# A change to a kernel

A Trainium2 kernel in Tile. Each change is traced through the code before it is run; then its result is given, and at the end why.

## The inputs

From the reference program:

~~~python
D_MODEL = 1024
BATCH = 1
SEQ = 2048
DEPTH = 1
DEC_BATCH = 1
DEC_SEQ = 32
PAST_LEN = 128
CHUNK = 64
HEAD_DIM = 64
N_HEADS_A = 4
N_HEADS_B = 8
WIDTH_A = N_HEADS_A * 2 * HEAD_DIM
WIDTH_B = N_HEADS_B * HEAD_DIM
MIX_WIDTH = WIDTH_A + WIDTH_B
IN_COLS = 3 * WIDTH_A + 3 * WIDTH_B
D_FF = 4 * D_MODEL
D_PLE = 256
N_BUCKETS = 32
MAX_DISTANCE = 128
BAND_CHUNKS = 8
WINDOW_B = BAND_CHUNKS * CHUNK
BAND_LEN = WINDOW_B + CHUNK
REL_CLIP = 128
Q_BLOCK = 128
EPS = 1e-6
SUBLN_EPS = 1e-5
NEG = -1e30
kernel_name = "hymba_diff_band_stream_step"
_drawn_inputs = setup_inputs
def setup_inputs(seed: int = 0) -> dict:
    key = jax.random.key(seed)
    ks = jax.random.split(key, 32)
    f32 = jnp.float32
    nrm = lambda k, shape, s: jax.random.normal(k, shape, f32) * s
    cache_b_len = min(WINDOW_B, PAST_LEN)
    return {
        "x_prompt": nrm(ks[0], (BATCH, SEQ, D_MODEL), 1.0),
        "x_sample": nrm(ks[1], (DEC_BATCH, DEC_SEQ, D_MODEL), 1.0),
        "cache_a_k": nrm(ks[2], (DEPTH, DEC_BATCH, PAST_LEN, N_HEADS_A, 2, HEAD_DIM), 1.0),
        "cache_a_v": nrm(ks[3], (DEPTH, DEC_BATCH, PAST_LEN, N_HEADS_A, 2 * HEAD_DIM), 1.0),
        "cache_b_k": nrm(ks[4], (DEPTH, DEC_BATCH, cache_b_len, N_HEADS_B, HEAD_DIM), 1.0),
        "cache_b_v": nrm(ks[5], (DEPTH, DEC_BATCH, cache_b_len, N_HEADS_B, HEAD_DIM), 1.0),
        "p_prompt": nrm(ks[6], (DEPTH, BATCH, SEQ, D_PLE), 1.0),
        "p_sample": nrm(ks[7], (DEPTH, DEC_BATCH, DEC_SEQ, D_PLE), 1.0),
        "t5_table": nrm(ks[8], (N_BUCKETS, N_HEADS_A), 0.5),
        "g_attn": 1.0 + nrm(ks[9], (DEPTH, D_MODEL), 0.02),
        "w_in": nrm(ks[10], (DEPTH, D_MODEL, IN_COLS), D_MODEL ** -0.5),
        "lambda_q1": nrm(ks[11], (DEPTH, HEAD_DIM), 0.1),
        "lambda_k1": nrm(ks[12], (DEPTH, HEAD_DIM), 0.1),
        "lambda_q2": nrm(ks[13], (DEPTH, HEAD_DIM), 0.1),
        "lambda_k2": nrm(ks[14], (DEPTH, HEAD_DIM), 0.1),
        "subln_g": 1.0 + nrm(ks[15], (DEPTH, 2 * HEAD_DIM), 0.02),
        "band_table": nrm(ks[16], (DEPTH, 2 * REL_CLIP + 1, N_HEADS_B), 0.5),
        "out_norm_b": 1.0 + nrm(ks[17], (DEPTH, WIDTH_B), 0.02),
        "w_out": nrm(ks[18], (DEPTH, MIX_WIDTH, D_MODEL), MIX_WIDTH ** -0.5),
        "g_mlp": 1.0 + nrm(ks[19], (DEPTH, D_MODEL), 0.02),
        "w_up": nrm(ks[20], (DEPTH, D_MODEL, D_FF), D_MODEL ** -0.5),
        "w_down": nrm(ks[21], (DEPTH, D_FF, D_MODEL), D_FF ** -0.5),
        "w_ple_gate": nrm(ks[22], (DEPTH, D_MODEL, D_MODEL), D_MODEL ** -0.5),
        "w_ple_proj": nrm(ks[23], (DEPTH, D_PLE, D_MODEL), D_PLE ** -0.5),
        "g_final": 1.0 + nrm(ks[24], (D_MODEL,), 0.02),
    }
def setup_inputs(seed=0):
    import zlib
    import numpy as np
    out = dict(_drawn_inputs(seed))
    spreads = {}
    factors = {'lambda_k2': 3.428,
     'subln_g': 6.488,
     'out_norm_b': 5.487,
     'g_mlp': 3.777,
     'g_final': 2.847}
    for name, (base, spread) in spreads.items():
        noise = np.random.default_rng([zlib.crc32(name.encode()), seed]).standard_normal(out[name].shape)
        drawn = base * np.exp(spread * noise) if base else spread * noise
        out[name] = __import__('jax').numpy.asarray(drawn.astype(out[name].dtype))
    for name, factor in factors.items():
        out[name] = (out[name] * factor).astype(out[name].dtype)
    return out
~~~

## The kernel

This version passes the check below. Parts that the changes do not touch are left out, as marked.

~~~python
import math
from contextlib import ExitStack
from itertools import chain, islice
import numpy as np
import concourse.bacc as bacc
import concourse.bass as bass
import concourse.tile as tile
from concourse import mybir
from concourse.bass_utils import run_bass_kernel_spmd
from concourse.masks import make_identity
F32 = mybir.dt.float32
F32R = mybir.dt.float32r
AF = mybir.ActivationFunctionType
ALU = mybir.AluOpType
AX = mybir.AxisListType
PSUM = bass.MemoryType.PSUM
P = 128
D = 1024
SP = 2048
SS = 32
T = SP + SS
PAST = 128
KC = SP + PAST + SS
HD = 64
DFF = 4096
DPLE = 256
NEG = -1e30
EPS = 1e-6
SUBLN_EPS = 1e-5
LAM_INIT = 0.8 - 0.6 * math.exp(-0.3 * 0)
BLK = 544
SUBS = {
    0: [(0, 512)],
    1: [(0, 512)],
    2: [(0, 512)],
    3: [(0, 272), (272, 272)],
}
BN = {0: 512, 1: 512, 2: 512, 3: 544}
HALVES = [(0, 1), (2, 3)]
def toks(b):
    out = []
    for i in range(4):
        out.append((i * P, P))
    if b == 3:
        out.append((512, SS))
    return out
def t5_bucket(rel):
    n = abs(rel)
    b = n if n < 8 else 8 + sum(n >= t for t in (12, 16, 23, 32, 46, 64, 91))
    return b + (16 if rel > 0 else 0)
def onehots():
    oa = np.zeros((32, 384), np.float32)
    for d in range(383):
        oa[t5_bucket(d - 255), d] = 1.0
    ob = np.zeros((P, 2, 768), np.float32)
    for d in range(767):
        i = max(d - 639, -128) + 128
        ob[i % P, i // P, d] = 1.0
    return oa, ob
MM = 2
GS = 3
OW = 1
KBW = 1184
JA0 = [(0, 1), (2, 3)]
JA1 = [(4, 5), (6, 7, 8)]
JB = [(0, 1), (2, 3), (4, 5), (6, 7, 8)]
ONP = (28, 1, 6)
ONQ = (8, 1, 1)
PW = 272
O1, O2, O3 = 3, 5, 3
def drain(gen):
    for _ in gen:
        pass
def weave2(main, sides, at):
    n = 0
    for _ in main:
        for i, side in enumerate(sides):
            if n in (at[0] + i * at[1], at[0] + i * at[1] + at[2]):
                next(side, None)
        n += 1
    for side in sides:
        drain(side)
def weave(main, side, step, i=0, n=1):
    for _ in main:
        if i % step == 0:
            for _ in range(n):
                next(side, None)
        i += 1
    drain(side)
class Rings:
    def __init__(self, *rings):
        self.rings, self.i = rings, 0
    def tile(self, *args, **kw):
        pool, kw["tag"] = self.rings[self.i % len(self.rings)]
        self.i += 1
        return pool.tile(*args, **kw)
class Lean:
    def __init__(self, pool, cap):
        self.pool, self.cap = pool, cap
    def tile(self, *args, bufs=1, **kw):
        return self.pool.tile(*args, bufs=max(bufs - self.cap, 1), **kw)
class Parts:
    def __init__(self, tiles, per):
        self.tiles, self.per = tiles, per
    def __getitem__(self, idx):
        k = idx[1]
        return self.tiles[k // self.per][(idx[0], k % self.per) + tuple(idx[2:])]
class Sized:
    def __init__(self, pool, aw, whole=False):
        self.pool, self.aw, self.whole = pool, aw, whole
    def tile(self, *args, **kw):
        return self.pool.tile(*args, **kw)
class Even:
    whole = False
    def __init__(self, pool, aw):
        self.pool, self.aw, self.n = pool, aw, 0
    def tile(self, shape, dt, tag, name):
        w = shape[1]
        t = self.pool.tile([P, 576], dt, tag=tag, name=name)
        o = 32 if w > 512 else 64 - 64 * (self.n % 2)
        self.n += 1
        return t[:, o : o + w]
class Kern:
    def __init__(self, tc, a):
        self.tc = tc
        self.nc = tc.nc
        self.a = a
        self.nt = 3
        self.pieces = None
        self.spaced = None
    def dma(self, dst, src):
        if dst.dtype == F32R:
            dst = dst.bitcast(F32)
        if src.dtype == F32R:
            src = src.bitcast(F32)
        return self.nc.sync.dma_start(dst, src)
    def pool_tt(self, out, a, b, op):
        nc = self.nc
        if len(out.shape) == 2:
            n = out.shape[1]
            m = -(-n // PW)
            for i in range(m):
                sl = slice(n * i // m, n * (i + 1) // m)
                nc.gpsimd.tensor_tensor(out[:, sl], a[:, sl], b[:, sl], op=op)
            return
        k, n = out.shape[1:]
        if n > PW:
            for i in range(k):
                self.pool_tt(out[:, i], a[:, i], b[:, i], op)
            return
        s = PW // n
        for i in range(0, k, s):
            sl = slice(i, min(i + s, k))
            nc.gpsimd.tensor_tensor(out[:, sl], a[:, sl], b[:, sl], op=op)
    def split(self, hi, lo, raw, hi_eng="act", lo_eng="pool"):
        nc = self.nc
        if hi_eng == "act":
            nc.scalar.activation(hi, raw, AF.Copy)
        else:
            nc.vector.tensor_copy(hi, raw)
        if lo_eng == "pool":
            self.pool_tt(lo, raw, hi.bitcast(F32), ALU.subtract)
        else:
            nc.vector.tensor_tensor(lo, raw, hi.bitcast(F32), op=ALU.subtract)
    def wunit(self, src, shape, hi_eng="act", lo_eng="pool", pool=None):
        nc = self.nc
        if pool is None:
            raw = self.rawp.tile([P] + shape, F32, bufs=2, name="wr")
        else:
            raw = pool.tile([P] + shape, F32, tag="wr0", bufs=4, name="wr0")
        self.dma(raw, src)
        if self.pieces is not None:
            n = shape[0] // 2
            parts = []
            for x in range(2):
                parts.append(self.piece([n] + shape[1:]))
                self.split(*parts[x], raw[:, n * x : n * x + n], hi_eng, lo_eng)
            return tuple(Parts([p[i] for p in parts], n) for i in range(2))
        if pool is None:
            o = 48 if shape == [4, 256] else 0
            hi, lo = [
                self.wp.tile([P, 1152], F32R, tag=x, bufs=3, name=x)[:, o : o + 1024].rearrange(
                    "p (k c) -> p k c", c=shape[1]
                )
                for x in ("wh", "wl")
            ]
        else:
            hi = pool.tile([P] + shape, F32R, tag="wh0", bufs=4, name="wh0")
            lo = pool.tile([P] + shape, F32R, tag="wl0", bufs=4, name="wl0")
        self.split(hi, lo, raw, hi_eng, lo_eng)
        return hi, lo
    def piece(self, shape):
        return [r.tile([P] + shape, F32R, name="piece") for r in self.pieces]
    def mm3(self, ps, terms, start=True, stop=True):
        nc = self.nc
        n = len(terms)
        for i, (lh, ll, rh, rl) in enumerate(terms):
            nc.tensor.matmul(ps, lh, rh, start=start and i == 0, stop=False)
            nc.tensor.matmul(ps, lh, rl, start=False, stop=False)
            nc.tensor.matmul(ps, ll, rh, start=False, stop=stop and i == n - 1)
    def rsqrt(self, pool, src, n, scale, eps, eng, tag="rs", np_=P, bufs=None, out=None, vtag=None):
        nc = self.nc
        v = pool.tile([P, n], F32, tag=vtag or tag + "v", bufs=bufs, name="rsv")[:np_]
        nc.scalar.activation(v, src, AF.Copy, scale=scale, bias=eps)
        y0 = pool.tile([P, n], F32, tag=tag + "y", bufs=bufs, name="rsy")[:np_]
        nc.scalar.activation(y0, v, AF.Ln)
        nc.scalar.activation(y0, y0, AF.Exp, scale=-0.5)
        eng.tensor_tensor(v, v, y0, op=ALU.mult)
        eng.tensor_tensor(v, v, y0, op=ALU.mult)
        eng.tensor_scalar(v, v, -0.5, 1.5, op0=ALU.mult, op1=ALU.add)
        out = y0 if out is None else out
        eng.tensor_tensor(out, y0, v, op=ALU.mult)
        return out
    def xsrc(self, t0, n):
        a = self.a
        if t0 < SP:
            return a["x_prompt"][0, t0 : t0 + n, :]
        return a["x_sample"][0, t0 - SP : t0 - SP + n, :]
    def consts(self, cp):
        nc, a = self.nc, self.a
        self.ident = cp.tile([P, P], F32, name="ident")
        make_identity(nc, self.ident)
        ones = cp.tile([P, P], F32, name="ones")
        nc.gpsimd.memset(ones, 1.0)
        self.ones = cp.tile([P, P], F32R, name="ones_r")
        nc.vector.tensor_copy(self.ones, ones)
        def cols(name, ap, k):
            t = cp.tile([P, k], F32, name=name)
            self.dma(t, ap)
            return t
        self.g_attn = cols("g_attn_s", a["g_attn"], 8)
        self.rcol = cp.tile([P, 17], F32, name="rcol")
    def gains(self, cp):
        nc, a = self.nc, self.a
        def cols(name, ap, k):
            t = cp.tile([P, k], F32, name=name)
            self.dma(t, ap)
            return t
        self.g_mlp = cols("g_mlp_s", a["g_mlp"], 8)
        self.g_final = cols("g_final_s", a["g_final"], 8)
        self.g_b = cols("g_b_s", a["out_norm_b"], 4)
        self.g_sub = cols("g_sub_s", a["subln_g"], 1)
        nc.vector.tensor_scalar(self.g_sub, self.g_sub, 1.0 - LAM_INIT, None, op0=ALU.mult)
    def lam(self, cp, wk):
        nc, a = self.nc, self.a
        lv = wk.tile([P, 4, HD], F32, name="lv")
        for i, n in enumerate(("lambda_q1", "lambda_k1", "lambda_q2", "lambda_k2")):
            self.dma(lv[:, i], a[n].broadcast_to([P, HD]))
        pr = wk.tile([P, 2, HD], F32, name="lpr")
        nc.vector.tensor_tensor(pr[:, 0], lv[:, 0], lv[:, 1], op=ALU.mult)
        nc.vector.tensor_tensor(pr[:, 1], lv[:, 2], lv[:, 3], op=ALU.mult)
        s = wk.tile([P, 2], F32, name="lsum")
        nc.vector.tensor_reduce(s, pr, axis=AX.X, op=ALU.add)
        e = wk.tile([P, 2], F32, name="lexp")
        nc.scalar.activation(e, s, AF.Exp)
        self.nlam = cp.tile([P, 1], F32, name="nlam")
        nc.vector.tensor_tensor(self.nlam, e[:, 1:2], e[:, 0:1], op=ALU.subtract)
        nc.vector.tensor_scalar(self.nlam, self.nlam, -LAM_INIT, None, op0=ALU.add)
    def biases(self, wk, ps):
        nc, a = self.nc, self.a
        oa = wk.tile([32, 384], F32, name="oa")
        self.dma(oa, a["onehot_a"])
        ob = wk.tile([P, 2, 768], F32, name="ob")
        self.dma(ob, a["onehot_b"])
        ta = wk.tile([32, 4], F32, name="ta")
        self.dma(ta, a["t5_table"])
        tb = wk.tile([P, 2, 8], F32, name="tb")
        self.dma(tb, a["band_table"][0, 0:256].rearrange("(c p) h -> p c h", p=P))
        pa = ps.tile([P, 512], F32, tag="tp", name="pa")
        nc.tensor.matmul(pa[:4, :384], ta, oa, start=True, stop=True)
        va = wk.tile([4, 384], F32, name="va_row")
        nc.vector.tensor_copy(va, pa[:4, :384])
        nc.vector.tensor_scalar(va, va, va[:, 0:1], None, op0=ALU.subtract)
        vb = wk.tile([8, 768], F32, name="vb_row")
        for c0, n in ((0, 512), (512, 256)):
            pb = ps.tile([P, 512], F32, tag="tp", name="pb")
# ... lines 277 to 293 left out
    def dram(self, shape, dt, name):
        return self.dp.tile(shape, dt, name=name)
    def bias_a(self, pool, h):
        nc = self.nc
        t = pool.tile([P, 512], F32, tag="ba", bufs=1, name="ba")
        src = self.dba[h, 127 : 127 + P * 383].rearrange("(p c) -> p c", c=383)[:, :256]
        self.dma(t[:, 256:512], src)
        nc.gpsimd.memset(t[:, 0:256], 0.0)
        nc.gpsimd.memset(t[0:64, 448:512], NEG)
        return t
    def bias_b(self, pool, h):
        nc = self.nc
        t = pool.tile([P, 640], F32, tag="bb", bufs=2, name="bb")
        src = self.dbb[h, 127 : 127 + P * 767].rearrange("(p c) -> p c", c=767)[:, :640]
        self.dma(t, src)
        nc.gpsimd.memset(t[0:64, 576:640], NEG)
        nc.gpsimd.memset(t[64:128, 0:64], NEG)
        return t
    def scratch(self):
        self.xT = self.a["x_t"]
        self.pT = self.a["p_t"]
        self.qS = self.dram([8, 2, 64, 9, 2, 256], F32, "qS")
        self.kS = self.dram([8, 2, P, KC], F32, "kS")
        self.vS = [self.dram([KC, D], F32, "vSa"), self.dram([KC, D], F32, "vSb")]
        self.oT = self.dram([P, 8, T], F32, "oT")
        self.hS = self.dram([P, 8, T], F32, "hS")
        self.rS = self.dram([P, T], F32, "rS")
        self.rB = self.dram([P, T], F32, "rB")
    def actpair(self, b):
        n = BN[b]
        tiles = [self.act.tile([P, 8 * BLK], F32R, tag="act", name=x) for x in ("aH", "aL")]
        return [t[:, : 8 * n].rearrange("p (k c) -> p k c", c=n) for t in tiles]
    def rows(self, b, sg):
        self.rb[b] = sg.tile([P, BLK], F32, tag="rbt", bufs=3, name="rbt")
    def prep(self, b, acts, pp, mm, tag, first=None):
# ... lines 329 to 331 left out
        for i, (c0, n) in enumerate(toks(b)):
            t0 = 512 * b + c0
            xt = pp.tile([P, 8, P], F32, tag="xt", name="xt")
# ... lines 335 to 349 left out
            x = pp.tile([P, D], F32, tag="x", name="x")
            self.dma(x[:n], self.xsrc(t0, n))
            st = pp.tile([P, 1], F32, tag="st", name="st")
# ... lines 353 to 355 left out
            def spread(r=r, c0=c0, n=n):
                nc.tensor.transpose(rp[:, c0 % 512 : c0 % 512 + n], r.broadcast_to([n, P]), self.ident[:n, :n])
            late.append(spread)
            yield
        rp = mm.tile([P, 512], F32, tag=tag, name="rp")
# ... lines 361 to 363 left out
        if b == 3:
            rp = mm.tile([P, 512], F32, tag=tag, name="rp")
            late[4]()
            nc.scalar.activation(self.rb[b][:, 512 : 512 + SS], rp[:, :SS], AF.Copy)
    def ktok(self, b):
        if b < 3:
            return [(0, 512 * b, 512)]
        return [(0, 512 * b, 512), (512, SP + PAST, SS)]
    def vunits(self, grp, c, **kw):
        return [self.wunit(self.a["w_v"][4 * i + 2 * grp + c], [4, 256], **kw) for i in range(2)]
    def vwide(self, b, i, u, acts, sg, mm):
# ... lines 375 to 378 left out
        ps = mm.tile([P, 512], F32, tag="mm", name="vps")
# ... lines 380 to 386 left out
        raw = sg.tile([P, 512], F32, tag="vraw0", bufs=2, name="vraw")
        nc.scalar.activation(raw, ps, AF.Copy, scale=self.rcol[:, 4 * b + i : 4 * b + i + 1])
        hl = sg.tile([P, 4, 2, P], F32R, tag="vhl0", bufs=2, name="vhl")
# ... lines 390 to 392 left out
    def vtile(self, b, i, grp, c, u, acts, sg, mm):
# ... lines 394 to 399 left out
        ps = mm.tile([P, 512], F32, tag="mm", name="vps")
# ... lines 401 to 407 left out
        raw = sg.tile([P, 256], F32, tag="vraw", bufs=2, name="vraw")
        nc.scalar.activation(raw[:n], ps[:n, :256], AF.Copy, scale=self.rcol[:n, 4 * b + i : 4 * b + i + 1])
        hl = sg.tile([P, 256 // dv, 2, dv], F32R, tag="vhl", bufs=2, name="vhl")
# ... lines 411 to 423 left out
    def proj(self, half, grp, acts, sg, mm, vs=range(2), gs=range(4)):
# ... lines 425 to 432 left out
        for g in gs:
            gi = 4 * grp + g
            for kind in range(2):
                wh, wl = self.wunit(a["w_qk"][8 * grp + 4 * kind + g], [8, P])
                for b in half:
                    aH, aL = acts[b]
                    hi = sg.tile([P, BLK], F32R, tag="qh", bufs=2, name="qh")
                    lo = sg.tile([P, BLK], F32R, tag="ql", bufs=2, name="ql")
                    if kind == 1:
                        raw = sg.tile([P, BLK], F32, tag="kr", bufs=2, name="kr")
                    for s0, n in SUBS[b]:
                        ps = mm.tile([P, 512], F32, tag="mm", name="qps")
# ... lines 445 to 483 left out
    def caches(self, sg, tp):
        nc, a = self.nc, self.a
        for grp in range(2):
# ... lines 487 to 489 left out
            tf = sg.tile([P, BLK], F32, tag="kr", bufs=2, name="ckr")[:, :512]
            self.dma(tf, ck)
            hi = sg.tile([P, BLK], F32R, tag="qh", bufs=2, name="ckh")[:, :512]
            lo = sg.tile([P, BLK], F32R, tag="ql", bufs=2, name="ckl")[:, :512]
# ... lines 494 to 500 left out
            for c in range(2):
                raw = sg.tile([P, 256], F32, tag="vraw", bufs=2, name="cvr")
                self.dma(raw, cv[:, 256 * c : 256 * c + 256])
                hl = sg.tile([P, nh // 2, 2, dv], F32R, tag="vhl", bufs=2, name="cvhl")
# ... lines 505 to 525 left out
    def attn_a(self, js, pool, ps_s, ps_t, ps_o):
# ... lines 527 to 530 left out
        for g in range(4):
            q = self.queries(g, js[0], pool)
            kts = [self.kpool.tile([P, 2, 1024], F32R, tag="ka", bufs=2, name="ka") for _ in range(0, nk, 1024)]
            if last:
                ks = pool.tile([P, 2, PAST + SS], F32R, tag="ks", bufs=1, name="ks")
# ... lines 536 to 550 left out
    def queries(self, g, j, pool):
        if j is None:
            q = pool.tile([P, 2, 2, SS], F32R, tag="qs", bufs=1, name="qs")
        else:
            q = self.qpool.tile([P, 2, 2, 256], F32R, tag="q", bufs=2, name="q")
        self.load_q(q, g, (0, 1), j)
        return q
    def attn_a_pair(self, g, j, ka, ba, pool, ps_s, ps_t, ps_o, late, first=None):
# ... lines 559 to 568 left out
        for qi, t in enumerate(tiles):
# ... lines 570 to 582 left out
            e = [
                pool.tile([P, 2048 if not self.small else 1024], F32, tag=f"e{m}", bufs=2, name="e")
                for m in range(2)
            ]
            mx = pool.tile([P, 2, 4], F32, tag="mx", bufs=2, name="mx")
            nm = pool.tile([P, 2], F32, tag="nm", bufs=2, name="nm")
            z = pool.tile([P, 2], F32, tag="z", bufs=2, name="z")
            c = pool.tile([P, 2], F32, tag="c", bufs=2, name="c")
            for m in range(2):
                for bi, (k0, n, near) in enumerate(blocks):
                    s = ps_s.tile([P, 512], F32, tag="s", name="s")[:nr, :n]
# ... lines 594 to 602 left out
                    dst = e[m][:nr, k0 - kb : k0 - kb + n]
                    top = mx[:nr, m, bi : bi + 1]
                    if near is None:
                        nc.vector.tensor_scalar(dst, s, 0.0, -3e38, op0=ALU.add, op1=ALU.max, accum_out=top)
                    else:
                        nc.vector.tensor_tensor_reduce(
                            dst, s, ba[:nr, near : near + n], 1.0, -3e38, ALU.add, ALU.max, top
                        )
                nmx = nm[:nr, m : m + 1]
# ... lines 612 to 629 left out
        o = ps_o.tile([P, 512], F32, tag="o", name="o")
        for c0 in range(0, len(kts), 4):
            ch = kts[c0 : c0 + 4]
            v = pool.tile([P, 4, 2, P], F32R, tag="v", bufs=2, name="v")
# ... lines 634 to 649 left out
            if fresh:
                self.spaced = pool
                pool.tile([P, 48], F32, tag="gap0", bufs=1, name="gap")
            pH = pool.tile([P, 4, 256], F32R, tag="pH", bufs=2, name="pH")
            pL = pool.tile([P, 4, 256], F32R, tag="pL", bufs=2, name="pL")
            if fresh:
                pool.tile([P, 80], F32, tag="gap1", bufs=1, name="gap")
            for qi, w in enumerate(ws):
# ... lines 658 to 661 left out
                tp = ps_t.tile([P, 4, P], F32, tag="tp", name="tpp")
# ... lines 663 to 680 left out
        os_ = pool.tile([P, 256], F32, tag="os", bufs=2, name="os")[:, :nq]
        nc.scalar.activation(os_, o[:, :nq], AF.Copy)
        sq = pool.tile([P, 256], F32, tag="sq", bufs=1, name="sq")[:, :nq]
        nc.gpsimd.tensor_tensor(sq, os_, os_, op=ALU.mult)
        sh = pool.tile([P, 256], F32R, tag="sh", bufs=1, name="sh")[:, :nq]
        sl_ = pool.tile([P, 256], F32R, tag="sl", bufs=1, name="sl")[:, :nq]
        self.split(sh, sl_, sq, "dve", "pool")
        ss = ps_o.tile([P, 512], F32, tag="o", name="ss")[:, :nq]
# ... lines 689 to 695 left out
    def attn_b(self, js, pool, ps_s, ps_t, ps_o):
# ... lines 697 to 701 left out
        def step(first):
            ins = first()
            if late:
                with self.tc.issue_after(ins):
                    late.pop(0)()
        for h in range(8):
            gi, m = 4 + h // 2, h % 2
            bb = self.bias_b(pool, h)
            kt = pool.tile([P, KBW], F32R, tag="kb", bufs=2, name="kbt")
            for hl in range(2):
                self.dma(kt[64 * hl : 64 * hl + 64, : ke - kb], self.kS[gi, hl, 64 * m : 64 * m + 64, kb:ke])
            q = pool.tile([P, 2, 2, 256], F32R, tag="q", bufs=2, name="q")
            self.load_q(q, gi, (m,), js[0], 2)
            qs = [q[:, 0], q[:, 1]]
            if last:
                qn = pool.tile([P, 1, 2, SS], F32R, tag="qn", bufs=1, name="qn")
                self.load_q(qn, gi, (m,), None)
                qs.append(qn[:, 0])
            tt = pool.tile([64, BLK], F32, tag="t1", bufs=2, name="t1")
            nv = (ke - kb) // P
            v = pool.tile([P, KBW // P + 1, P], F32R, tag="vb", bufs=2, name="vbt")
# ... lines 723 to 739 left out
    def then(self, f, g):
        def both():
            f()
            g()
        return both
    def attn_b_pair(self, h, j, kt, v, kb, bb, q, t1, pool, ps_s, ps_t, ps_o, step, late):
# ... lines 746 to 754 left out
        for qi, t in enumerate(tiles):
# ... lines 756 to 770 left out
            def first(qi=qi, nr=nr, k0=k0, n=n, b0=b0, nb=nb, w=w, held=held):
                e = pool.tile([P, 640], F32, tag="e", bufs=4, name="eb")[:nr, :n]
                st = pool.tile([P, 5], F32, tag="st", bufs=4, name="stb")[:nr]
                held.append(e)
                for i in range(nb):
                    s = ps_s.tile([P, 512], F32, tag="s", name="sb")[:nr, :w]
# ... lines 777 to 790 left out
            def second(qi=qi, nr=nr, kts=kts, held=held, end=t is tiles[-1]):
                if qi == 0:
                    fresh = pool is not self.spaced
                    if fresh:
                        self.spaced = pool
                        pool.tile([P, 96], F32, tag="gap0", bufs=1, name="gap")
                    px.append(pool.tile([P, 6, 2, 256], F32R, tag="p", bufs=2, name="pb"))
                    if fresh:
                        pool.tile([P, 32], F32, tag="gap1", bufs=1, name="gap")
                p = px[0]
                e = held[0]
                for x0 in range(0, len(kts), 4):
                    ch = kts[x0 : x0 + 4]
                    tp = ps_t.tile([P, 4, P], F32, tag="tp", name="tpb")
# ... lines 805 to 819 left out
    def attn_b_out(self, samp, nq, spans, kfirst, kb, v, p, t1, ps_o):
        nc = self.nc
        o = ps_o.tile([P, 512], F32, tag="o", name="ob").rearrange("p (i c) -> p i c", i=2)
# ... lines 823 to 839 left out
    def raw_o(self, wk, k, t0, n):
        t = wk.tile([P, BLK], F32, tag="tmp", bufs=self.nt, name="oraw")[:, :n]
        self.dma(t, self.oT[:, k, t0 : t0 + n])
        return t
    def onorm(self, b, wk, ps, tag, dst, out=None, room=None):
        nc = self.nc
        n, t0 = BN[b], 512 * b
        if room is None:
            sq = wk.tile([P, BLK], F32, tag="acc", bufs=2, name="sqacc")[:, :n]
        else:
            room, sq = room
            sq = sq.tile([P, sq.aw], F32, tag="u", name="sqacc")[:, :n]
            room = room.tile([P, 8, n], F32, tag="h", name="oraws")[:, :4]
# ... lines 853 to 861 left out
    def oload(self, b, wk, up, out, r=None):
        nc = self.nc
        n, t0 = BN[b], 512 * b
        if isinstance(up, tuple):
            oact = up[0].tile([P, 8, n], F32R, tag="h", name="oact")
            oact = [
                [oact[:, k] for k in range(8)],
                [up[1].tile([P, up[1].aw], F32R, tag="u", name="ou") for _ in range(8)],
            ]
        elif up.whole:
            oact = [up.tile([P, 8, up.aw], F32R, tag="act", name="oact") for _ in range(2)]
            oact = [[t[:, k, :n] for k in range(8)] for t in oact]
        else:
            oact = [[up.tile([P, n], F32R, tag="u", name="ou") for k in range(8)] for _ in range(2)]
        out[b] = oact
        for k in range(8):
            if k == 4 and r is not None:
                r = r.pop()
            elif k == 4:
                r = wk.tile([P, BLK], F32, tag="r", bufs=2, name="rb")[:, :n]
# ... lines 882 to 889 left out
    def outproj(self, b, wk, oact, ps, acc):
        nc, a = self.nc, self.a
        n, t0 = BN[b], 512 * b
        sq = wk.tile([P, BLK], F32, tag="acc", bufs=2, name="sqacc2")[:, :n]
        acc.append(sq)
        for d in range(8):
            wh, wl = self.wunit(a["w_out"][d], [8, P])
            h = wk.tile([P, BLK], F32, tag="tmp", bufs=self.nt, name="hd")[:, :n]
            self.dma(h, self.xT[:, d, t0 : t0 + n])
            for s0, sn in SUBS[b]:
                p = ps.tile([P, 512], F32, tag="mm", name="ops")[:, :sn]
                self.mm3(
                    p,
                    [
                        (wh[:, k], wl[:, k], oact[0][k][:, s0 : s0 + sn], oact[1][k][:, s0 : s0 + sn])
                        for k in range(8)
                    ],
                )
                nc.vector.tensor_tensor(h[:, s0 : s0 + sn], h[:, s0 : s0 + sn], p, op=ALU.add)
            if d == 0:
                nc.scalar.activation(sq, h, AF.Square)
            else:
                tmp = wk.tile([P, BLK], F32, tag="tmp", bufs=self.nt, name="tmp")[:, :n]
                nc.scalar.activation(tmp, h, AF.Square)
                self.pool_tt(sq, sq, tmp, ALU.add)
            self.dma(self.hS[:, d, t0 : t0 + n], h)
            yield
    def cnorm(self, b, wk, act, out, r=None):
        nc = self.nc
        n, t0 = BN[b], 512 * b
        cH = act.tile([P, 8, act.aw], F32R, tag="act", name="cH")
        cL = act.tile([P, 8, act.aw], F32R, tag="act", name="cL")
        out[b] = (cH, cL)
        if r is None:
            r = wk.tile([P, BLK], F32, tag="r", bufs=2, name="rl")[:, :n]
            self.dma(r, self.rS[:, t0 : t0 + n])
        for k in range(8):
            tmp = wk.tile([P, BLK], F32, tag="tmp", bufs=self.nt, name="tmp")[:, :n]
# ... lines 928 to 933 left out
    def cparts(self, b, wk, cs, out, r):
# ... lines 935 to 939 left out
        for x in names:
            tiles = [cs.tile([P, 4 * 272], F32R, tag="cs", name="cs") for _ in range(2)]
            ops[x] = [t[:, 48 : 48 + 4 * m].rearrange("p (k c) -> p k c", c=m) for t in tiles]
        out[b] = ops
        for k in range(4):
            c = []
            for i in range(2):
                tmp = wk.tile([P, BLK], F32, tag="tmp", bufs=self.nt, name="tmp")[:, :n]
# ... lines 948 to 955 left out
            def parts(*which):
                for x, e in which:
                    self.split(ops[x][0][:, k], ops[x][1][:, k], raw[x], "act", e)
# ... lines 959 to 965 left out
    def cstage(self, b, up, out, r):
# ... lines 967 to 971 left out
        def parts(k, *which):
            for x, raw in which:
                t = up.tile([P, n], F32R, tag="u", name="cst")
                self.split(t[:, :m], t[:, m:], raw, "act", "dve")
                self.dma(out[x][:, :, k], t.rearrange("p (i c) -> p i c", i=2))
        late = ()
        for k in range(4):
            c = []
            for i in range(2):
                tmp = up.tile([P, n], F32, tag="u", name="ct")
# ... lines 982 to 999 left out
    def cload(self, b, cs, out, parts):
        m = BN[b] // 2
        out[b] = {}
        for x in parts:
            out[b][x] = [cs.tile([P, 4, 272], F32R, tag="cs", name="cs")[:, :, :m] for _ in range(2)]
            for i in range(2):
                self.dma(out[b][x][i], parts[x][:, i])
    def colnorm(self, *args):
        out = []
        drain(self.colnorm2(*args, out))
        return out[0]
    def colnorm2(self, sq, b, scale, wk, tp, tag, dst, out):
        nc = self.nc
        n, t0, subs = BN[b], 512 * b, SUBS[b]
        sh = wk.tile([P, BLK], F32R, tag="sh", bufs=1, name="sh")[:, :n]
        sl = wk.tile([P, BLK], F32R, tag="sl", bufs=1, name="sl")[:, :n]
        self.split(sh, sl, sq, "act", "dve")
        yield
        r = wk.tile([P, BLK], F32, tag="r", bufs=2, name="r")[:, :n]
        for s0, sn in subs:
            ss = tp.tile([P, 512], F32, tag=tag, name="css")[:, :sn]
# ... lines 1021 to 1034 left out
    def mlp_up(self, ch, nf, blocks, st, wk, up, mm):
# ... lines 1036 to 1040 left out
        for f, b in order:
# ... lines 1042 to 1046 left out
            uh = up.tile([P, up.aw], F32R, tag="u", name="uh")
            ul = up.tile([P, up.aw], F32R, tag="u", name="ul")
            us[f, b] = (uh, ul)
            for s0, sn in SUBS[b]:
                ps = mm.tile([P, 512], F32, tag="mm", name="ups")[:, :sn]
# ... lines 1052 to 1055 left out
                r = wk.tile([P, BLK], F32, tag="tmp", bufs=self.nt, name="relu")[:, :sn]
                nc.scalar.activation(r, ps, AF.Relu)
                nc.scalar.activation(r, r, AF.Square)
                self.split(uh[:, s0 : s0 + sn], ul[:, s0 : s0 + sn], r, "act", "pool")
        return us
    def mlp_down(self, ch, nf, blocks, us, st, wk, mm):
        nc = self.nc
        nd = 8 // nf
        for dh in range(nf):
            wh, wl = self.wunit(self.a["w_down"][nf * ch + dh], [nf, P * nd])
            for d in range(nd):
                dd = nd * dh + d
                for b in blocks:
                    h = st[b][0]
                    for s0, sn in SUBS[b]:
                        ps = mm.tile([P, 512], F32, tag="mm", name="dps")[:, :sn]
# ... lines 1072 to 1085 left out
    def mlp(self, blocks, st, wk, up, mm, md):
        nf = 2
        prev = None
        for ch in range(DFF // (P * nf)):
            us = self.mlp_up(ch, nf, blocks, st, wk, up, mm)
            yield
            if prev is not None:
                self.mlp_down(ch - 1, nf, blocks, prev, st, wk, md)
            prev = us
        self.mlp_down(ch, nf, blocks, prev, st, wk, md)
    def along(self, c, m):
        for _ in c:
            yield
        for _ in range(3):
            next(m)
            yield
    def mlp7(self, b, hh, box, ops, wk, up, mm, md):
# ... lines 1103 to 1105 left out
        def downs(ch, us):
            for dh in range(2):
                wh, wl = self.wunit(self.a["w_down"][2 * ch + dh], [2, 512])
                for d in range(4):
                    for s0, sn in SUBS[b]:
                        ps = md.tile([P, 512], F32, tag="mm", name="dps")[:, :sn]
# ... lines 1112 to 1127 left out
        def prod(out, more, w, x):
            ps = banks.tile([P, 512], F32, name="ups")[:, :m]
            self.mm3(ps, [(w[0][:, k], w[1][:, k], ops[x][0][:, k], ops[x][1][:, k]) for k in range(4)])
            if more is None:
                nc.scalar.activation(out, ps, AF.Copy)
            else:
                nc.vector.tensor_tensor(out, more, ps, op=ALU.add)
            return out
        def square(u, r, lo_eng):
            nc.scalar.activation(r, r, AF.Relu)
            nc.scalar.activation(r, r, AF.Square)
            self.split(*u, r, "act", lo_eng)
        def tmp(name, w):
            return wk.tile([P, BLK], F32, tag="tmp", bufs=self.nt, name=name)[:, :w]
        def weights(ch, w, piece):
            raws = []
            for i in range(2):
                raws.append(self.rawp.tile([P, 8, P], F32, bufs=2, name="wr"))
# ... lines 1146 to 1154 left out
            s2 = self.sums.tile([P, 4, P], F32, tag="s2", bufs=1, name="s2")
# ... lines 1156 to 1168 left out
        lead = hh.tile([P, 8, BLK], F32R, tag="h", name="lead").rearrange("p k c -> p (k c)")
# ... lines 1170 to 1175 left out
        h = hh.tile([P, 8, BLK], F32, tag="h", name="h")
# ... lines 1177 to 1179 left out
        for ch in range(DFF // (2 * P)):
# ... lines 1181 to 1184 left out
            for f in range(2):
                us.append([up.tile([P, n], F32R, tag="u", name=x) for x in ("uh", "ul")])
# ... lines 1187 to 1208 left out
    def hparts(self, b, wk, up, out):
        n, t0 = BN[b], 512 * b
        hH, hL = [[up.tile([P, n], F32R, tag="u", name="hu") for k in range(8)] for _ in range(2)]
        out.append((hH, hL))
        for k in range(8):
            raw = wk.tile([P, BLK], F32, tag="tmp", bufs=self.nt, name="hraw")[:, :n]
            self.dma(raw, self.hS[:, k, t0 : t0 + n])
            self.split(hH[k], hL[k], raw, "act", "dve")
            if k in (2, 5):
                yield
    def ptile(self, b, up, wk):
        n, t0 = BN[b], 512 * b
        pT = [[up.tile([P, n], F32R, tag="u", name="pT") for _ in range(2)] for _ in range(2)]
        for k in range(2):
            raw = (
                up.tile([P, n], F32, tag="u", name="praw") if wk is None
                else wk.tile([P, BLK], F32, tag="tmp", bufs=self.nt, name="praw")
            )[:, :n]
            self.dma(raw, self.pT[:, k, t0 : t0 + n])
            self.split(pT[0][k][:, :n], pT[1][k][:, :n], raw, "act", "dve")
        return pT
    def gate(self, b, h, up, act, md, wk=None, made=None, pT=None):
# ... lines 1231 to 1236 left out
        elif wk is None and act.aw is None:
            hc = [act.tile([P, 4, 272], F32R, tag="cs", name="hc").rearrange("p a b -> p (a b)") for _ in range(8)]
            hH, hL = [[hc[4 * i + k // 2][:, BLK * (k % 2) : BLK * (k % 2) + n] for k in range(8)] for i in range(2)]
        elif wk is None:
            hH = act.tile([P, 8, act.aw], F32R, tag="act", name="hH")
            hL = act.tile([P, 8, act.aw], F32R, tag="act", name="hL")
            hH, hL = [[t[:, k, :n] for k in range(8)] for t in (hH, hL)]
        else:
            hH, hL = [[up.tile([P, n], F32R, tag="u", name="hu") for k in range(8)] for _ in range(2)]
# ... lines 1246 to 1248 left out
        for dq in range(2):
            ph, pl = self.wunit(a["w_ple_proj"][dq], [2, 512])
            for d4 in range(4):
                d = 4 * dq + d4
                wh, wl = self.wunit(a["w_ple_gate"][d], [8, P])
                for s0, sn in SUBS[b]:
                    pg = md.tile([P, 512], F32, tag="mm", name="gps")[:, :sn]
# ... lines 1256 to 1259 left out
                    sg = (
                        up.tile([P, sn], F32, tag="u", name="sig") if wk is None
                        else wk.tile([P, BLK], F32, tag="tmp", bufs=self.nt, name="sig")
# ... lines 1263 to 1269 left out
                    pq = md.tile([P, 512], F32, tag="mm", name="pps")[:, :sn]
# ... lines 1271 to 1289 left out
    def final(self, b, h, wk, mm):
# ... lines 1291 to 1293 left out
        sq = wk.tile([P, BLK], F32, tag="acc", bufs=2, name="sqy")[:, :n]
        for k in range(8):
            tmp = sq if k == 0 else wk.tile([P, BLK], F32, tag="tmp", bufs=self.nt, name="ysq")[:, :n]
# ... lines 1297 to 1309 left out
        sh = wk.tile([P, BLK], F32R, tag="sh", bufs=1, name="sh")
        sl = wk.tile([P, BLK], F32R, tag="sl", bufs=1, name="sl")
        r = wk.tile([P, BLK], F32, tag="r", bufs=2, name="ry")
        for s0, sn in SUBS[b]:
# ... lines 1314 to 1316 left out
            ss = mm.tile([P, 512], F32, tag="mm", name="yss")[:, :sn]
# ... lines 1318 to 1341 left out
    def run(self):
        tc, nc, a = self.tc, self.nc, self.a
        with ExitStack() as top:
            def opened(stack, name, bufs, space=None, side="left"):
                kw = {} if space is None else {"space": space}
                return stack.enter_context(
                    tc.tile_pool(name=name, bufs=bufs, side=side, reuse_waits="tile", **kw)
                )
            nc.scalar.preload_act_table_set("natural_log_exp_and_others")
            cp = opened(top, "cp", 1)
            self.dp = opened(top, "dp", 1, bass.MemoryType.DRAM)
            wpx = ExitStack()
            self.wp = opened(wpx, "wp", 3)
            self.rawp = Rings((self.wp, "wr"))
            opened(top, "edge", 1, side="right").tile([P, 56], F32, name="edge")
            cp.tile([P, 24], F32, name="round")
            mm = opened(top, "mm", MM, PSUM)
            mmx = ExitStack()
            mm0 = mz = mm
# ... lines 1361 to 1363 left out
            psx = ExitStack()
            ps_s = opened(psx, "pss", 4 - MM, PSUM, "right")
            ps_t = opened(psx, "pst", 2, PSUM, "right")
            ps_o = opened(psx, "pso", 1, PSUM, "right")
            self.scratch()
            s12 = ExitStack()
            self.act = opened(s12, "act", 4)
            sg = opened(s12, "sg", 2)
            self.rb = {}
            with ExitStack() as x:
                pp = opened(x, "pp0", 3, side="right")
                wv = opened(x, "wv0", 1, side="right")
                pp.tile([P, 120], F32, tag="gap", bufs=1, name="gap")
                acts = {b: self.actpair(b) for b in HALVES[0]}
                for b in HALVES[0]:
                    self.rows(b, sg)
                def first():
                    self.consts(cp)
                ring = Rings((ps_s, "s"), (ps_t, "tp"))
                todo = [(b, i) for b in HALVES[0] for i in range(4)]
                gen = (y for b in HALVES[0] for y in self.prep(b, acts, pp, ring, "s", first if b == 0 else None))
                next(gen)
                units = [self.wunit(a["w_v0"][i], [2, 512], pool=wv) for i in range(4)]
                next(gen)
                next(gen)
                self.gains(cp)
                for b, i in todo:
                    self.vwide(b, i, units, acts, wv, mm)
                    next(gen, None)
            ppx = ExitStack()
            pp = opened(ppx, "pp", 1)
            self.rawp = Rings((self.wp, "wr"), (opened(ppx, "wr3", 1), "wr"))
            with ExitStack() as x:
                wk = opened(x, "setup", 1, side="right")
                self.lam(cp, wk)
                self.biases(wk, ps_t)
                drain(self.proj(HALVES[0], 0, acts, sg, mm, vs=()))
            self.small = True
            mark = tc.tile_snap_priority()
            with ExitStack() as x:
                self.qpool = self.kpool = pool = opened(x, "a0", 1, side="right")
                for js in JA0:
                    self.attn_a(js, pool, ps_s, ps_t, ps_o)
            drain(self.proj((0,), 1, acts, sg, mm))
            def lifted(gen):
                while True:
                    with tc.high_priority(tc.tile_snap_priority() - mark):
                        done = next(gen, self) is self
                    if done:
                        return
                    yield
            acts[2] = self.actpair(2)
            self.rows(2, sg)
            weave(self.proj((1,), 1, acts, sg, mm), lifted(self.prep(2, acts, pp, mm, "mm")), 3)
            acts[3] = self.actpair(3)
            self.rows(3, sg)
            bx = ExitStack()
            bp = opened(bx, "b", 1, side="right")
            tb = Rings((ps_t, "tp"), (ps_t, "tp"), (third, "mm"))
            for js in JB[: len(JB) // 2]:
                self.attn_b(js, bp, ps_s, tb, ps_o)
            weave(self.proj((2,), 1, acts, sg, mz), lifted(self.prep(3, acts, pp, mz, "mm")), 3)
            ppx.close()
            self.rawp = Rings((self.wp, "wr"))
            self.caches(sg, tp)
            drain(self.proj((3,), 1, acts, sg, mz))
            wqx = ExitStack()
            wq = opened(wqx, "wq", 1, side="right")
            for js in JB[len(JB) // 2 :]:
                self.attn_b(js, bp, ps_s, ps_t, ps_o)
            def proj_a():
                yield from self.proj(HALVES[1], 0, acts, sg, mz, gs=range(GS))
                for b in HALVES[1]:
                    yield from self.proj((b,), 0, acts, sg, mz, vs=(), gs=range(GS, 4))
            ro = {b: [] for b in HALVES[0]}
            weave2(proj_a(), [self.onorm(0, wq, mm, "mm", None, ro[0])], ONP)
            s12.close()
            self.small = False
            sq_ = ExitStack()
            actq = Sized(opened(sq_, "actq", 2), 512, True)
            oa = {}
            drain(self.oload(0, wq, actq, oa, ro[0]))
            wqx.close()
            bx.close()
            wk = opened(sq_, "wk", 1)
            fk = opened(sq_, "fk", 1)
            fk.tile([P, 64], F32, name="round")
            hq = opened(sq_, "hq", 1)
            uq = Sized(opened(sq_, "uq", 8), 512)
            self.qpool = opened(sq_, "ak", 1)
            mz = mm
            sy = Rings((ps_s, "s"), (ps_t, "tp"), (ps_s, "s"), (ps_t, "tp"))
            with ExitStack() as x:
                pool = opened(x, "a1", 1, side="right")
                self.kpool = Rings((self.qpool, "ka"), (self.qpool, "ka"), (Lean(pool, 1), "ka"))
                for js in JA1:
                    self.attn_a(js, pool, sy, sy, ps_o)
            self.nt = 4
            acc, cn, st = {}, {}, {}
            def norms(b, act, ps):
                self.colnorm(acc[b][0], b, 1.0 / D, wk, ps, "mm", self.rS)
                yield
                yield from self.cnorm(b, wk, act, cn)
            acc = {b: [] for b in range(4)}
            g = self.onorm(1, wk, mm, "mm", None, ro[1], (hq, uq))
            for i, _ in enumerate(self.outproj(0, wk, oa[0], mm, acc[0])):
                if i in (O1, O2):
                    next(g, None)
                if i == O2:
                    g = self.oload(1, wk, (hq, uq), oa, ro[1])
                if i >= O2:
                    for _ in range(O3):
                        next(g, None)
            drain(g)
            weave(self.outproj(1, wk, oa[1], mm, acc[1]), norms(0, actq, mm), 1, 1)
            up = Even(opened(top, "uh", 20, side="right"), BLK)
            oxs = ExitStack()
            ox = opened(oxs, "ox", 1, side="right")
            def hload(pool, w, b):
                h = pool.tile([P, 8, w], F32, tag="h", name="h")
                self.dma(h[:, :, : BN[b]], self.hS[:, :, 512 * b : 512 * b + BN[b]])
                return h
            for b in HALVES[0]:
                if b == 1:
                    drain(self.cnorm(1, wk, actq, cn))
                    drain(self.oload(2, ox, up, oa))
                    oxs.close()
                h = hload(hq, 512, b)
                m = self.mlp((b,), {b: (h,) + cn[b]}, wk, uq, mm, mm)
                if b == 0:
                    next(m)
                    self.colnorm(acc[1][0], 1, 1.0 / D, wk, mm, "mm", self.rS)
                weave2(m, [self.onorm(i, wk, mm, "mm", self.rB) for i in HALVES[1]] if b == 0 else [], ONQ)
                if b == 0:
                    self.dma(self.hS[:, :, 512 * b : 512 * b + 512], h)
            drain(self.gate(1, h, uq, actq, mm))
            psx.close()
            mmx.close()
            mm = mm0
            md = opened(top, "md", 8 - MM, PSUM, "right")
            drain(self.final(1, h, wk, mm))
            sq_.close()
            wpx.close()
            self.wp = opened(top, "wp4", 6)
            wx = opened(top, "wx", 2, side="right")
            self.sums = wx
            self.pieces = [Rings(*[(self.wp, t)] * 3, (wx, t)) for t in ("wh", "wl")]
            wk = opened(top, "wk4", 1, side="right")
            fk = opened(top, "fk4", 1, side="right")
            self.nt = 8
            self.rawp = Rings((self.wp, "wr"), (wk, "wr"))
            cs = Sized(opened(top, "cs", 14, side="right"), None)
            ops = {}
            with ExitStack() as x:
                act = Sized(opened(x, "acth", 2), BLK, True)
                pT = self.ptile(0, up, wk)
                weave(self.outproj(2, wk, oa[2], md, acc[2]), self.oload(3, wk, act, oa), 1, 0, 2)
                g = self.outproj(3, wk, oa[3], md, acc[3])
                made = []
                hp = self.hparts(0, wk, up, made)
                for _ in range(3):
                    next(g)
                    next(hp, None)
                r2 = self.colnorm(acc[2][0], 2, 1.0 / D, wk, mm, "mm", None)
                c = self.cparts(2, wk, cs, ops, r2)
                weave(g, islice(c, 2), 1)
            hh = [opened(top, f"hh{i}", 1) for i in range(2)]
            h = hload(hh[0], BLK, 0)
            g = self.gate(0, h, up, None, md, wk, made[0], pT)
            next(g)
            box = []
            m = self.mlp7(2, hh[1], box, ops[2], wk, up, mm, md)
            weave(g, self.along(c, m), 1)
            f = self.final(0, h, wk, mm)
            for _ in range(2):
                next(m)
            h = box[0]
            r3 = self.colnorm(acc[3][0], 3, 1.0 / D, wk, mm, "mm", None)
            parts = {}
            weave(m, chain(f, self.cstage(3, up, parts, r3)), 1)
            g = self.gate(2, h, up, None, md, wk)
            next(g)
            self.cload(3, cs, ops, parts)
            box = []
            m = self.mlp7(3, hh[0], box, ops[3], wk, up, mm, md)
            weave(g, self.along(iter(range(3)), m), 1)
            f = self.final(2, h, wk, mm)
            for _ in range(2):
                next(m)
            h = box[0]
            weave(m, f, 1)
            g = self.gate(3, h, up, cs, md)
            f = self.final(3, h, wk, mm)
            weave(g, f, 1)
OUTS = {
    "y_t": (P, 8, T),
    "ka_pt": (512, SP),
    "va_p": (SP, 512),
    "kb_pt": (512, 512),
    "vb_p": (512, 512),
    "ka_st": (512, SS),
    "va_s": (SS, 512),
    "kb_st": (512, SS),
    "vb_s": (SS, 512),
}
def columns(*parts):
    t = np.concatenate(parts).T
    return np.ascontiguousarray(t.reshape(-1, P, T).transpose(1, 0, 2))
def tiled(w, k, c):
    r = w.shape[0] // (k * P)
    w = w.reshape(r, k, P, -1, c).transpose(0, 3, 2, 1, 4)
    return np.ascontiguousarray(w.reshape(-1, P, k, c))
def kernel(**inputs):
    arrays = {k: np.ascontiguousarray(v) for k, v in inputs.items()}
    w_in = arrays.pop("w_in")[0]
    arrays["w_qk"] = tiled(np.concatenate([w_in[:, :1024], w_in[:, 1536:2560]], 1), 8, P)
    arrays["w_v"] = tiled(np.concatenate([w_in[:, 1024:1536], w_in[:, 2560:]], 1), 4, 256)
    arrays["w_v0"] = tiled(w_in[:, 1024:1536], 2, 512)
    for n, k, c in (("w_out", 8, P), ("w_up", 8, P), ("w_down", 2, 512), ("w_ple_gate", 8, P), ("w_ple_proj", 2, 512)):
        arrays[n] = tiled(arrays[n][0], k, c)
    for n in ("cache_a_v", "cache_b_v"):
        arrays[n] = arrays[n].reshape(PAST, 512)
    ck = [arrays.pop(n).reshape(PAST, 4, P) for n in ("cache_a_k", "cache_b_k")]
    arrays["ck_t"] = np.ascontiguousarray(np.stack(ck).transpose(0, 3, 2, 1)).reshape(2, P, 512)
    arrays["x_t"] = columns(arrays["x_prompt"][0], arrays["x_sample"][0])
    arrays["p_t"] = columns(arrays.pop("p_prompt")[0, 0], arrays.pop("p_sample")[0, 0])
    for n in ("g_attn", "g_mlp", "out_norm_b", "subln_g", "g_final"):
        arrays[n] = np.ascontiguousarray(arrays[n].reshape(-1, P).T)
    arrays["onehot_a"], arrays["onehot_b"] = onehots()
    nc = bacc.Bacc("TRN2", target_bir_lowering=False, num_devices=1, dynamic_dma_scratch_size=1024)
    a = {}
    for n, v in arrays.items():
        a[n] = nc.dram_tensor(n, v.shape, mybir.dt.from_np(v.dtype), kind="ExternalInput").ap()
    for n, s in OUTS.items():
        a[n] = nc.dram_tensor(n, s, F32, kind="ExternalOutput").ap()
# ... lines 1599 to 1616 left out
~~~

## The check

Each version is built for the chip and then run in the instruction-level simulator with its race detector on. The run must end, and the outputs must be finite and agree with the reference within bounds. A version can fail by a data race, a semaphore race, a deadlock, NaN or inf, wrong values, a read of memory that it has not written, or a refusal by the build. The simulator fills memory that was never written with NaN and refuses most reads of bytes that still belong to an earlier tile. Tile gives a tile its slot at its first write; tiles of one tag take their slots in the order in which the code first writes them, while other ready work may be reordered; a deadlock over slots is found when the kernel is built. The race detector takes semaphore waits and drains, with what follows from them, as order. Queue order serves between TensorE's matmuls and transposes, except in the row-tile case below; on another engine it does not order a compute instruction's write after an earlier compute instruction's read, whatever the distance. It also counts as data races, when nothing orders them, two engines on one PSUM bank and 32-partition quadrant, reads included; two matmuls from different row tiles of one tiling mode into one bank and quadrant; and two Pool instructions in which different Q7 cores both read or both write the same 16 partitions, the cores being counted from each operand's start partition. A wait on an engine's compute instruction covers its earlier compute instructions. Most reads of SBUF or PSUM bytes last written under another tensor's name are refused, padding included.

## Change 1, to the kernel above

~~~diff
--- before.py
+++ after.py
@@ -113,13 +113,11 @@
 class Even:
     whole = False
     def __init__(self, pool, aw):
-        self.pool, self.aw, self.n = pool, aw, 0
+        self.pool, self.aw = pool, aw
     def tile(self, shape, dt, tag, name):
         w = shape[1]
-        t = self.pool.tile([P, 576], dt, tag=tag, name=name)
-        o = 32 if w > 512 else 64 - 64 * (self.n % 2)
-        self.n += 1
-        return t[:, o : o + w]
+        o = 32 if w > 512 else 64
+        return self.pool.tile([P, 640], dt, tag=tag, name=name)[:, o : o + w]
 class Kern:
     def __init__(self, tc, a):
         self.tc = tc
@@ -1476,7 +1474,7 @@
                         next(g, None)
             drain(g)
             weave(self.outproj(1, wk, oa[1], mm, acc[1]), norms(0, actq, mm), 1, 1)
-            up = Even(opened(top, "uh", 20, side="right"), BLK)
+            up = Even(opened(top, "uh", 19, side="right"), BLK)
             oxs = ExitStack()
             ox = opened(oxs, "ox", 1, side="right")
             def hload(pool, w, b):
~~~

### Trace

1. The diff, hunk by hunk.
 - Hunk 1: `Even` loses its counter `n`. Each tile of tag "u" grows from 576 to 640 float32 columns, and the view starts at column 32 for w > 512, otherwise at 64.
 - Hunk 2: pool "uh" goes from 20 to 19 slots. It touches every user of `up`: `oload(2, ...)`, `ptile`, `hparts`, `gate`, `mlp7`, `cstage`. No PSUM bank, explicit semaphore or DRAM index changes.

2. Are the new views inside their tile? For w = 512 the view is 64..576; for w = 544 it is 32..576; for w = 272 (`up.tile([P, sn], ...)`) it is 64..336. All lie below 640. Starts of 256 and 128 bytes are multiples of 4. Each writer and reader uses the same returned view, so the padding is not introduced into any read. This closes on `[:, o : o + w]`.

3. Is there space? One slot was 2304 bytes and is now 2560, so the pool goes from 20 × 2304 = 46080 to 19 × 2560 = 48640. Late in `run`, with small tiles rounded to 32 bytes:
 - cp is about 1920 and edge 224.
 - wp4 has wh and wl 6 × 2048 each plus wr 2 × 4096: 32768.
 - wx has four pieces and s2: 10240.
 - wk4 has tmp 17408, r 4352, acc 4352, sh and sl 4352, wr 8192: 38656.
 - cs is 14 × 4352 = 60928, and hh is 2 × 17408 = 34816.
 - The sum with uh is 228192. The Trainium skill gives 224 KiB = 229376 active bytes; less the kernel's `dynamic_dma_scratch_size=1024`, about 228352 remain. It fits only narrowly as far as printed tags show. The pool "acth", 2 × 17408, occupies the same amount before hh opens. Left-out lines of `final` and `mlp7` could add a tag, so this margin is not proof.

4. In the earlier phase with uq and actq, the sum is about 199 KB, and ox adds tmp 4 × 2176 and r 2 × 2176 for roughly 212 KB. No space trouble there.

5. How many "u" slots are live at once? `oload(2, ox, up, oa)` is neither tuple nor whole, so it takes `[up.tile([P, n], F32R, tag="u", name="ou") for k in range(8)] for _ in range(2)`: 16 tiles, kept for `outproj(2)`. Then `pT = self.ptile(0, up, wk)` takes 2 × 2 = 4 more; with `wk` given, praw is from wk. That makes 20 tiles against 19 slots.

6. Does that first excess hang? The last pT tile, `pT[1][1]`, is first written by the DVE subtract of k = 1 and needs one ou released. The ou tiles are read by `outproj(2)`, which reads no pT. Other ready work may be scheduled before the blocked write; praw holds one of eight tmp slots meanwhile. When `outproj(2)` finishes its matmuls, ou slots free up. So this place by itself costs a delay and does not close a cycle.

7. What comes next in tag order? `hparts(0, wk, up, made)` allocates 16 "hu" tiles and writes them in order hH[0], hL[0], ..., hH[7], hL[7]. The four pT tiles are still wanted: `self.gate(0, h, up, None, md, wk, made[0], pT)` receives both. With 19 slots: pT takes 4, then hH[0] through hH[7] and hL[0] through hL[6] take the other 15. hL[7] is tile 20 and has no slot.

8. Can any of the 19 be released before hL[7] is written? The gate's inner matmul lines are left out, but its inputs and loop are printed: dq in 0..1, d4 in 0..3, each with a `gps` product from `w_ple_gate` [8, P], which has eight k-chunks, and a `pps` product from `w_ple_proj`. The eight-chunk product at d = 0 sums over all k and needs hL[7]; the same hu tiles serve d = 1 to 7. The pT tiles serve the `pps` products up to d = 7. Releases depend on all accessors, so no hu and no pT is released before the gate has run. The gate cannot complete d = 0 without hL[7], and hL[7] cannot get a slot without a release. Reordering other work does not help.

9. Does the same occur later? `gate(2, h, up, None, md, wk)` takes the `else` branch with 16 "hu"; no pT is passed, so it presumably makes four there, on left-out lines. Again 20, but after the first cycle.

10. Weighing: views are legal and the space sum fits narrowly. The slot cycle at `hparts(0)` with pT arises on every schedule and is found when the kernel is built. The forecast is a deadlock over the tag "u"; a space refusal through unseen tags is the lesser possibility.

Verdict before the run: it deadlocks (chance of passing: 4 in 100).

### Result

The version deadlocked.

~~~text
DeadlockException: Deadlock detected!
Tile hu_23192 (needed by I-23366, InstTensorTensor from kernel.py::162) is waiting for a slot of tag 'u' of pool 'uh' (bufs=19); all of that tag's slots are held by hu_23177, hu_23178, hu_23179, hu_23180, hu_23181, hu_23182, hu_23183, hu_23184, hu_23185, hu_23186, hu_23187, hu_23188, hu_23189, hu_23190, hu_23191, pT_22698, pT_22699, pT_22700, pT_22701.
Tile h_24330 (needed by I-24331, InstDMACopy from kernel.py::134) is waiting for a slot of tag 'h' (without tag= or offset=, a tile's tag is its name) of pool 'hh1' (bufs=1); all of that tag's slots are held by lead_24076.
Tile wr_24158 (needed by I-24159, InstDMACopy from kernel.py::134) is waiting for a slot of tag 'wr' (without tag= or offset=, a tile's tag is its name) of pool 'wk4' (bufs=2); all of that tag's slots are held by wr_24077, wr_24087.
Tile piece_24094 (needed by I-24096, InstActivation from kernel.py::156) is waiting for a slot of tag 'wh' of pool 'wx' (bufs=2); all of that tag's slots are held by piece_23827, piece_23955.
Tile wr_24213 (needed by I-24214, InstDMACopy from kernel.py::134) is waiting for a slot of tag 'wr' (without tag= or offset=, a tile's tag is its name) of pool 'wp4' (bufs=2); all of that tag's slots are held by wr_24079, wr_24099.
Tile piece_24101 (needed by I-24103, InstActivation from kernel.py::156) is waiting for a slot of tag 'wh' of pool 'wp4' (bufs=6); all of that tag's slots are held by piece_23810, piece_23815, piece_23879, piece_24026, piece_24031, piece_24089.
Tile gps_24036 (needed by I-24037, InstMatmult from kernel.py::196) is waiting for a slot of tag 'mm' of pool 'md' (bufs=6); all of that tag's slots are held by gps_23832, gps_23884, gps_23960, pps_23863, pps_23915, pps_23991.
If the tiles on a line above must be live at the same time, raise bufs= for their tag or give some of them another tag.
  line 1597, in kernel: with tile.TileContext(nc, schedule_with_timeline_sim=True) as tc:
~~~

## Why change 1 failed

Another version passed the same check. Against the failing version:

~~~diff
--- before.py
+++ after.py
@@ -116,8 +116,9 @@
         self.pool, self.aw = pool, aw
     def tile(self, shape, dt, tag, name):
         w = shape[1]
-        o = 32 if w > 512 else 64
-        return self.pool.tile([P, 640], dt, tag=tag, name=name)[:, o : o + w]
+        t = self.pool.tile([P, 576], dt, tag=tag, name=name)
+        o = 32 if w > 512 else 0
+        return t[:, o : o + w]
 class Kern:
     def __init__(self, tc, a):
         self.tc = tc
@@ -1474,7 +1475,7 @@
                         next(g, None)
             drain(g)
             weave(self.outproj(1, wk, oa[1], mm, acc[1]), norms(0, actq, mm), 1, 1)
-            up = Even(opened(top, "uh", 19, side="right"), BLK)
+            up = Even(opened(top, "uh", 20, side="right"), BLK)
             oxs = ExitStack()
             ox = opened(oxs, "ox", 1, side="right")
             def hload(pool, w, b):
~~~

The pool "uh" is one slot short for tag "u". `pT = self.ptile(0, up, wk)` makes 2 × 2 = 4 tiles and `hparts(0, wk, up, made)` makes 2 × 8 = 16. All 20 go to `gate(0, h, up, None, md, wk, made[0], pT)`. With `opened(top, "uh", 19, side="right")` the four pT and the first 15 hu tiles take every slot.

The message agrees: 15 hu (hu_23177 to hu_23191) and pT_22698 to pT_22701 hold the slots. The waiter, hu_23192, is the last made, hL[7]; I-23366 is the `lo` subtract of `split(..., "act", "dve")`. The holders are released only after the gate reads them, and its `[8, P]` product over k needs hL[7], so the wait is circular. The deciding rule is the message's: all slots held by tiles that must be live together. The other lines (gps_24036, the piece and wr tiles, h_24330) are likely followers.

The repair's `opened(top, "uh", 20, side="right")` gives hL[7] its slot and cures the fault. Its return to `[P, 576]` only concerns space: by the printed tags, 20 slots of 640 columns would make the late sum 230752 bytes against about 228352 (not run).

On a chip. The build stops while the instructions are being ordered, so no program exists and nothing reaches a chip.

The trace in hindsight. The forecast was right. Steps 7 and 8 decided it: four pT and 16 hu tiles against 19 slots, with hL[7] the one left over. The message names the same holders and the same waiter. The late sum recounts to 228192 bytes, which fits only narrowly. Step 6, that the 16 ou tiles only delay pT, is settled, since all four pT tiles hold slots. Step 8 rested on left-out product lines of the gate, and step 9 on left-out pT lines; the first is borne out, the second not run. The second fault named as possible, a space refusal through unseen tags, is not reported; in the passing version the sum is 225632 bytes, so its margin is larger.

To carry over. When a change trades slots of a shared tag for wider tiles, count the tiles of that tag that one consumer must hold at once, here 16 hu and 4 pT for the gate, and compare that count with bufs before adding up bytes.
